# Layer-0 prologue: order of the SP loads, and interleaving of token norms with the modulation products on ScalarE and VectorE

A Trainium2 kernel in raw Bass, reviewed for correctness before it was run.

## The reference

~~~python
import math
import jax, jax.numpy as jnp
from jax import lax
import numpy as np
D_MODEL = 1024
BATCH = 1
SEQ = 512
DEPTH = 2
GRID_W = 64
CTX_LEN = 256
N_MIXERS = 4
EPS = 1e-6
ROPE_BASE = 10000.0
FOURIER_GROUPS = 8
DIFF_HEADS = 8
DIFF_HEAD_DIM = 64
DIFF_Q_BLOCK = 128
SSD_D_INNER = 2 * D_MODEL
SSD_HEAD_DIM = 64
SSD_HEADS = SSD_D_INNER // SSD_HEAD_DIM
SSD_STATE = 128
SSD_GROUPS = 8
SSD_CONV = 5
SSD_CONV_DIM = SSD_D_INNER + 2 * SSD_GROUPS * SSD_STATE
SSD_IN_DIM = SSD_D_INNER + SSD_CONV_DIM + 2 * SSD_HEADS
HGRN_HEAD_DIM = 128
HGRN_HEADS = D_MODEL // HGRN_HEAD_DIM
SCAN_CHUNK = 64
PEER_HEADS = 8
PEER_N_KEYS = 128
PEER_EXPERTS = PEER_N_KEYS ** 2
PEER_KEY_DIM = 256
PEER_TOPK = 16
PEER_BLOCK = 128
kernel_name = "hybrid_prefix_dit_fnet_diffattn_ssd_hgrn2_peer"
def rmsnorm(x, g):
    xf = x.astype(jnp.float32)
    y = xf * lax.rsqrt(jnp.mean(xf * xf, -1, keepdims=True) + EPS)
    return (y * g.astype(jnp.float32)).astype(x.dtype)
def group_rmsnorm(x, g, groups):
    shp = x.shape
    xf = x.astype(jnp.float32).reshape(*shp[:-1], groups, shp[-1] // groups)
    xf = xf * lax.rsqrt(jnp.mean(xf * xf, -1, keepdims=True) + EPS)
    return (xf.reshape(shp) * g.astype(jnp.float32)).astype(x.dtype)
def modulate(h, shift, scale):
    return h * (1 + scale) + shift
def axial_rope_tables(length, head_dim):
    rows = length // GRID_W
    row = jnp.repeat(jnp.arange(rows), GRID_W).astype(jnp.float32)
    col = jnp.tile(jnp.arange(GRID_W), rows).astype(jnp.float32)
    nf = head_dim // 4
    freqs = ROPE_BASE ** (-jnp.arange(nf, dtype=jnp.float32) / nf)
    ang = jnp.stack([row[:, None] * freqs, col[:, None] * freqs], axis=1)
    return jnp.cos(ang), jnp.sin(ang)
def apply_axial_rope(x, cos, sin):
    shp = x.shape
    nf = shp[-1] // 4
    xr = x.astype(jnp.float32).reshape(*shp[:-1], 2, 2, nf)
    bshape = (shp[1],) + (1,) * (x.ndim - 3) + (2, nf)
    c, s = cos.reshape(bshape), sin.reshape(bshape)
    xa, xb = xr[..., 0, :], xr[..., 1, :]
    out = jnp.stack([xa * c - xb * s, xb * c + xa * s], axis=-2)
    return out.reshape(shp).astype(x.dtype)
def depthwise_conv_centred(x, w, b):
    pad = (w.shape[0] - 1) // 2
    y = lax.conv_general_dilated(x, w[:, None, :].astype(x.dtype), window_strides=(1,),
                                 padding=[(pad, pad)], dimension_numbers=('NWC', 'WIO', 'NWC'),
                                 feature_group_count=x.shape[-1])
    return y + b
def chunked_gated_scan(q, k, v, log_f, s0, with_output):
    B, L, H, K = k.shape
    V = v.shape[-1]
    Q = SCAN_CHUNK
    nc = L // Q
    def chunks(a):
        return a.reshape(B, nc, Q, *a.shape[2:]).swapaxes(0, 1)
    causal = jnp.tril(jnp.ones((Q, Q), bool))
    scalar_decay = log_f.shape[-1] == 1
    def body(S, inp):
        qc, kc, vc, gc = inp
        cs = jnp.cumsum(gc.astype(jnp.float32), axis=1)
        last = cs[:, -1]
        k_to_end = kc * jnp.exp(last[:, None] - cs)
        S_new = jnp.exp(last)[..., None] * S + jnp.einsum('bjhk,bjhv->bhkv', k_to_end, vc)
        if not with_output:
            return S_new, None
        seg = cs[:, :, None] - cs[:, None, :]
        decay = jnp.exp(jnp.where(causal[None, :, :, None, None], seg, -jnp.inf))
        if scalar_decay:
            w = jnp.einsum('bihk,bjhk->bijh', qc, kc) * decay[..., 0]
        else:
            w = jnp.einsum('bihk,bjhk,bijhk->bijh', qc, kc, decay)
        o = (jnp.einsum('bijh,bjhv->bihv', w, vc)
             + jnp.einsum('bihk,bhkv->bihv', qc * jnp.exp(cs), S))
        return S_new, o
    s_end, o = lax.scan(body, s0, (chunks(q), chunks(k), chunks(v), chunks(log_f)))
    if with_output:
        o = o.swapaxes(0, 1).reshape(B, L, H, V)
    return s_end, o
def context_then_latent_scan(ctx_in, lat_in, reverse, ctx_out):
    flip = (lambda a: jnp.flip(a, axis=1)) if reverse else (lambda a: a)
    qc, kc, vc, gc = [flip(a) for a in ctx_in]
    ql, kl, vl, gl = [flip(a) for a in lat_in]
    B, _, H, K = kc.shape
    s0 = jnp.zeros((B, H, K, vc.shape[-1]), jnp.float32)
    s_ctx, oc = chunked_gated_scan(qc, kc, vc, gc, s0, ctx_out)
    _, ol = chunked_gated_scan(ql, kl, vl, gl, s_ctx, True)
    return (flip(oc) if ctx_out else None), flip(ol)
def fourier_mixer(hc, hl, w_out, ctx_out):
    def mix(h):
        B, L, _ = h.shape
        hg = h.astype(jnp.float32).reshape(B, L, FOURIER_GROUPS, D_MODEL // FOURIER_GROUPS)
        f = jnp.fft.fft2(hg, axes=(1, 3), norm='ortho').real
        return f.reshape(B, L, D_MODEL).astype(h.dtype) @ w_out
    return (mix(hc) if ctx_out else None), mix(hl)
def diff_attention_mixer(hc, hl, w_in, lam, sub_g, w_out, depth_idx, ctx_out):
    H, Dh = DIFF_HEADS, DIFF_HEAD_DIM
    lam_init = 0.8 - 0.6 * math.exp(-0.3 * depth_idx)
    lamf = lam.astype(jnp.float32)
    lam_full = jnp.exp(jnp.sum(lamf[0] * lamf[1])) - jnp.exp(jnp.sum(lamf[2] * lamf[3])) + lam_init
    scale = Dh ** -0.5
    def proj(h):
        B, L, _ = h.shape
        q, k, v = jnp.split(h @ w_in, 3, axis=-1)
        return (q.reshape(B, L, H, 2, Dh) * scale, k.reshape(B, L, H, 2, Dh), v.reshape(B, L, H, 2 * Dh))
    qc, kc, vc = proj(hc)
    ql, kl, vl = proj(hl)
    B, L = hl.shape[:2]
    cos, sin = axial_rope_tables(L, Dh)
    ql, kl = apply_axial_rope(ql, cos, sin), apply_axial_rope(kl, cos, sin)
    keys = jnp.concatenate([kl, kc], axis=1)
    vals = jnp.concatenate([vl, vc], axis=1)
    def attend(q, k, v):
        s = jnp.einsum('bqhcd,bkhcd->bhcqk', q, k).astype(jnp.float32)
        p = jax.nn.softmax(s, axis=-1)
        a = p[:, :, 0] - lam_full * p[:, :, 1]
        return jnp.einsum('bhqk,bkhv->bqhv', a.astype(v.dtype), v)
    nb = L // DIFF_Q_BLOCK
    qb = ql.reshape(B, nb, DIFF_Q_BLOCK, H, 2, Dh).swapaxes(0, 1)
    ob = lax.map(lambda q: attend(q, keys, vals), qb)
    ol = ob.swapaxes(0, 1).reshape(B, L, H, 2 * Dh)
    def finish(o):
        o = rmsnorm(o, sub_g) * (1 - lam_init)
        return o.reshape(*o.shape[:2], H * 2 * Dh) @ w_out
    return (finish(attend(qc, kc, vc)) if ctx_out else None), finish(ol)
def ssd_mixer(hc, hl, w_in, conv_w, conv_b, a_log, dt_bias, d_skip, norm_g, w_out, ctx_out):
    a = -jnp.exp(a_log.astype(jnp.float32))
    rep = SSD_HEADS // SSD_GROUPS
    def project(h):
        B, L, _ = h.shape
        z, xbc, dt = jnp.split(h @ w_in, [SSD_D_INNER, SSD_D_INNER + SSD_CONV_DIM], axis=-1)
        xbc = jax.nn.silu(depthwise_conv_centred(xbc, conv_w, conv_b))
        xs, bm, cm = jnp.split(xbc, [SSD_D_INNER, SSD_D_INNER + SSD_GROUPS * SSD_STATE], axis=-1)
        xs = xs.reshape(B, L, SSD_HEADS, SSD_HEAD_DIM)
        bm = jnp.repeat(bm.reshape(B, L, SSD_GROUPS, SSD_STATE), rep, axis=2)
        cm = jnp.repeat(cm.reshape(B, L, SSD_GROUPS, SSD_STATE), rep, axis=2)
        dt = jax.nn.softplus(dt.astype(jnp.float32).reshape(B, L, 2, SSD_HEADS) + dt_bias.astype(jnp.float32))
        dirs = [(cm, bm * dt[:, :, d, :, None], xs, (dt[:, :, d] * a[d])[..., None]) for d in range(2)]
        return z, xs, dirs
    zc, xsc, dirs_c = project(hc)
    zl, xsl, dirs_l = project(hl)
    oc_f, ol_f = context_then_latent_scan(dirs_c[0], dirs_l[0], False, ctx_out)
    oc_b, ol_b = context_then_latent_scan(dirs_c[1], dirs_l[1], True, ctx_out)
    def finish(o, xs, z):
        B, L = o.shape[:2]
        y = o + xs.astype(jnp.float32) * d_skip.astype(jnp.float32)[:, None]
        y = y.reshape(B, L, SSD_D_INNER).astype(z.dtype)
        y = group_rmsnorm(y * jax.nn.silu(z), norm_g, SSD_GROUPS)
        return y @ w_out
    yc = finish(oc_f + oc_b, xsc, zc) if ctx_out else None
    return yc, finish(ol_f + ol_b, xsl, zl)
def hgrn2_mixer(hc, hl, w_in, lb, norm_g, w_out, ctx_out):
    lbh = lb.reshape(HGRN_HEADS, HGRN_HEAD_DIM)
    def project(h):
        B, L, _ = h.shape
        q, f_fw, f_bw, i_, g = jnp.split(h @ w_in, 5, axis=-1)
        heads = lambda t: t.reshape(B, L, HGRN_HEADS, HGRN_HEAD_DIM)
        q, v = heads(jax.nn.silu(q)), heads(i_)
        dirs = []
        for f_raw in (f_fw, f_bw):
            f = lbh + (1 - lbh) * jax.nn.sigmoid(heads(f_raw).astype(jnp.float32))
            dirs.append((q, 1 - f, v, jnp.log(f)))
        return g, dirs
    gc, dirs_c = project(hc)
    gl, dirs_l = project(hl)
    oc_f, ol_f = context_then_latent_scan(dirs_c[0], dirs_l[0], False, ctx_out)
    oc_b, ol_b = context_then_latent_scan(dirs_c[1], dirs_l[1], True, ctx_out)
    def finish(o, g):
        B, L = o.shape[:2]
        o = group_rmsnorm(o.reshape(B, L, D_MODEL).astype(g.dtype), norm_g, HGRN_HEADS)
        return (o * jax.nn.silu(g)) @ w_out
    yc = finish(oc_f + oc_b, gc) if ctx_out else None
    return yc, finish(ol_f + ol_b, gl)
def peer_ffn(h, w_q, keys, u, v):
    T, D = h.shape
    q = (h @ w_q).reshape(T, PEER_HEADS, 2, PEER_KEY_DIM // 2)
    s = jnp.einsum('thcd,hcnd->thcn', q, keys).astype(jnp.float32)
    sv, si = lax.top_k(s, PEER_TOPK)
    cand = sv[:, :, 0, :, None] + sv[:, :, 1, None, :]
    best, pos = lax.top_k(cand.reshape(T, PEER_HEADS, PEER_TOPK * PEER_TOPK), PEER_TOPK)
    idx1 = jnp.take_along_axis(si[:, :, 0], pos // PEER_TOPK, axis=-1)
    idx2 = jnp.take_along_axis(si[:, :, 1], pos % PEER_TOPK, axis=-1)
    expert = (idx1 * PEER_N_KEYS + idx2).reshape(T, PEER_HEADS * PEER_TOPK)
    gate = jax.nn.softmax(best, axis=-1).reshape(T, PEER_HEADS * PEER_TOPK)
    nb = T // PEER_BLOCK
    def block(args):
        hb, eb, gb = args
        act = jax.nn.gelu(jnp.einsum('tkd,td->tk', u[eb], hb), approximate=False)
        return jnp.einsum('tk,tkd->td', (gb * act).astype(hb.dtype), v[eb])
    out = lax.map(block, (h.reshape(nb, PEER_BLOCK, D), expert.reshape(nb, PEER_BLOCK, -1),
                          gate.reshape(nb, PEER_BLOCK, -1)))
    return out.reshape(T, D)
def setup_inputs(seed: int = 0) -> dict:
    key = jax.random.key(seed)
    ks = iter(jax.random.split(key, 40))
    D = D_MODEL
    def nrm(shape, scale):
        return jax.random.normal(next(ks), shape, jnp.float32) * scale
    def n_of(kind):
        return len(range(kind, DEPTH, N_MIXERS))
    nA, nB, nC, nD = n_of(0), n_of(1), n_of(2), n_of(3)
    dt0 = jnp.exp(jax.random.uniform(next(ks), (nC, 2, SSD_HEADS), jnp.float32,
                                     math.log(1e-3), math.log(1e-1)))
    return {
        "x": nrm((BATCH, SEQ, D), 1.0),
        "c": nrm((BATCH, D), 1.0),
        "ctx": nrm((BATCH, CTX_LEN, D), 1.0),
        "c_ctx": nrm((D,), 1.0),
        "w_mod": nrm((DEPTH, D, 6 * D), 0.5 * D ** -0.5),
        "b_mod": nrm((DEPTH, 6 * D), 0.02),
        "norm_g": 1.0 + nrm((DEPTH, 2, D), 0.02),
        "four_w_out": nrm((nA, D, D), D ** -0.5),
        "diff_w_in": nrm((nB, D, 3 * D), D ** -0.5),
        "diff_lam": nrm((nB, 4, DIFF_HEAD_DIM), 0.1),
        "diff_norm_g": 1.0 + nrm((nB, 2 * DIFF_HEAD_DIM), 0.02),
        "diff_w_out": nrm((nB, D, D), D ** -0.5),
        "ssd_w_in": nrm((nC, D, SSD_IN_DIM), D ** -0.5),
        "ssd_conv_w": nrm((nC, SSD_CONV, SSD_CONV_DIM), SSD_CONV ** -0.5),
        "ssd_conv_b": nrm((nC, SSD_CONV_DIM), 0.02),
        "ssd_a_log": jnp.log(jax.random.uniform(next(ks), (nC, 2, SSD_HEADS), jnp.float32, 1.0, 16.0)),
        "ssd_dt_bias": dt0 + jnp.log(-jnp.expm1(-dt0)),
        "ssd_d": 1.0 + nrm((nC, SSD_HEADS), 0.1),
        "ssd_norm_g": 1.0 + nrm((nC, SSD_D_INNER), 0.02),
        "ssd_w_out": nrm((nC, SSD_D_INNER, D), SSD_D_INNER ** -0.5),
        "hgrn_w_in": nrm((nD, D, 5 * D), D ** -0.5),
        "hgrn_lb": nrm((DEPTH, D), 0.1),
        "hgrn_norm_g": 1.0 + nrm((nD, D), 0.02),
        "hgrn_w_out": nrm((nD, D, D), D ** -0.5),
        "peer_wq": nrm((DEPTH, D, PEER_HEADS * PEER_KEY_DIM), D ** -0.5),
        "peer_keys": nrm((DEPTH, PEER_HEADS, 2, PEER_N_KEYS, PEER_KEY_DIM // 2), (PEER_KEY_DIM // 2) ** -0.5),
        "peer_u": nrm((DEPTH, PEER_EXPERTS, D), D ** -0.5),
        "peer_v": nrm((DEPTH, PEER_EXPERTS, D), 0.25),
        "final_g": 1.0 + nrm((D,), 0.02),
    }
def reference(x, c, ctx, c_ctx, w_mod, b_mod, norm_g, four_w_out, diff_w_in, diff_lam, diff_norm_g,
              diff_w_out, ssd_w_in, ssd_conv_w, ssd_conv_b, ssd_a_log, ssd_dt_bias, ssd_d, ssd_norm_g,
              ssd_w_out, hgrn_w_in, hgrn_lb, hgrn_norm_g, hgrn_w_out, peer_wq, peer_keys, peer_u, peer_v,
              final_g):
    B, L, D = x.shape
    C = ctx.shape[1]
    lower_bounds = jnp.cumsum(jax.nn.softmax(hgrn_lb.astype(jnp.float32), axis=0), axis=0)
    lower_bounds = lower_bounds - lower_bounds[0]
    xl, xc = x, ctx
    for i in range(DEPTH):
        last = i == DEPTH - 1
        kind, j = i % N_MIXERS, i // N_MIXERS
        mod_l = (jax.nn.silu(c) @ w_mod[i] + b_mod[i])[:, None, :]
        mod_c = (jax.nn.silu(c_ctx) @ w_mod[i] + b_mod[i])[None, None, :]
        sh1_l, sc1_l, ga1_l, sh2_l, sc2_l, ga2_l = jnp.split(mod_l, 6, axis=-1)
        sh1_c, sc1_c, ga1_c, sh2_c, sc2_c, ga2_c = jnp.split(mod_c, 6, axis=-1)
        hl = modulate(rmsnorm(xl, norm_g[i, 0]), sh1_l, sc1_l)
        hc = modulate(rmsnorm(xc, norm_g[i, 0]), sh1_c, sc1_c)
        ctx_out = not last
        if kind == 0:
            yc, yl = fourier_mixer(hc, hl, four_w_out[j], ctx_out)
        elif kind == 1:
            yc, yl = diff_attention_mixer(hc, hl, diff_w_in[j], diff_lam[j], diff_norm_g[j],
                                          diff_w_out[j], i, ctx_out)
        elif kind == 2:
            yc, yl = ssd_mixer(hc, hl, ssd_w_in[j], ssd_conv_w[j], ssd_conv_b[j], ssd_a_log[j],
                               ssd_dt_bias[j], ssd_d[j], ssd_norm_g[j], ssd_w_out[j], ctx_out)
        else:
            yc, yl = hgrn2_mixer(hc, hl, hgrn_w_in[j], lower_bounds[i], hgrn_norm_g[j],
                                 hgrn_w_out[j], ctx_out)
        xl = xl + ga1_l * yl
        hl = modulate(rmsnorm(xl, norm_g[i, 1]), sh2_l, sc2_l)
        if last:
            xl = xl + ga2_l * peer_ffn(hl.reshape(B * L, D), peer_wq[i], peer_keys[i],
                                       peer_u[i], peer_v[i]).reshape(B, L, D)
        else:
            xc = xc + ga1_c * yc
            hc = modulate(rmsnorm(xc, norm_g[i, 1]), sh2_c, sc2_c)
            tokens = jnp.concatenate([hl.reshape(B * L, D), hc.reshape(B * C, D)], axis=0)
            out = peer_ffn(tokens, peer_wq[i], peer_keys[i], peer_u[i], peer_v[i])
            xl = xl + ga2_l * out[:B * L].reshape(B, L, D)
            xc = xc + ga2_c * out[B * L:].reshape(B, C, D)
    return rmsnorm(xl, final_g)
_drawn_inputs = setup_inputs
def setup_inputs(seed=0):
    import zlib
    import numpy as np
    out = dict(_drawn_inputs(seed))
    spreads = {}
    factors = {'norm_g': 5.468, 'diff_lam': 2.69, 'diff_norm_g': 24.586, 'final_g': 7.412}
    for name, (base, spread) in spreads.items():
        noise = np.random.default_rng([zlib.crc32(name.encode()), seed]).standard_normal(out[name].shape)
        drawn = base * np.exp(spread * noise) if base else spread * noise
        out[name] = __import__('jax').numpy.asarray(drawn.astype(out[name].dtype))
    for name, factor in factors.items():
        out[name] = (out[name] * factor).astype(out[name].dtype)
    return out
~~~

## The kernel before

This version passed the check below.

Parts that the change does not touch are left out, as marked.

~~~python
import math
import concourse.bass as bass
from concourse import mybir
P = 128
D = 1024
KD = D // P
SEQ, CTX = 512, 256
LT, CT = SEQ // P, CTX // P
NT = LT + CT
GRID_W = 64
GROUPS = 8
HEADS, HEAD_DIM = 8, 64
ROPE_BASE = 10000.0
PEER_HEADS = 8
N_KEYS = 128
EXPERTS = N_KEYS * N_KEYS
TOPK = 16
EPS = 1e-6
LAM_INIT = 0.8 - 0.6 * 0.7408182206817179
SLOTS = 8
BATCH = 2
BATCHES = TOPK // BATCH
AHEAD_UNITS = 20
DIAGS = 4
SINGLE = 16
LOWEST = -3.0e38
EARLY = 4
LATE = 12 - EARLY
IN_STEPS = 5
LATE_SUMS = [1] * 11 + [0, 6, 4, 1, 1, 1]
X_AT = 0
MOD2_AT = 6144
H_AT = 18432
F_GAIN_AT = 12288
F_ROW_AT = 13312
F_AB_AT = 13312
F_EXTRA_AT = 13312
F_JUNK_AT = 15360
F_COLS_AT = 17024
F_Z_AT = 20200
F_Z2_AT = 26344
F_MINUS_AT = (26344, 26856)
F_DFT_L_AT = 27368
F_DFT_C_AT = 28136
F_DFT_G_AT = 28392
F_PLUS_AT = (28800, 54224)
F_SP64_AT = 29312
F_LATE_W_AT = (29672, 31720, 18152)
F_ONES_AT = 33768
F_C64_AT = 33896
F_SPEC_AT = 34280
F_GA1_AT = 34536
F_WMOD_AT = 36584
F_LOW_AT = (50920, 42728)
F_HIGH_AT = (44776, 38632)
F_SUM_AT = (36584, 40680)
F_YC_AT = 46824
F_YS_AT = 48360
F_W64_AT = 49896
F_LATE_ACC_AT = 53200
F_EVEN_AT = (55248, 55760)
# ... lines 62 to 65 left out
A_COLS_AT = 17536
A_KT_AT = 18152
A_V_AT = 24296
A_QT_AT = 30440
A_HT_AT = (6144, 8192, 9216, 10240)
A_HT2_AT = 49896
A_XN3_AT = 48872
A_ROW_AT = 34536
A_W_AT = (53200, 34536)
A_ROPE_AT = 55248
A_ROT_AT = 16512
A_TMP_AT = 17024
A_XN2_AT = 4096
A_SQ_AT = 42728
A_WQ0_AT = (48872, 44776)
A_KEYS0_AT = 51944
A_LAM_AT = 17280
A_PROB_AT = 36584
A_PROBT_AT = 41192
A_WO_AT = (34536, 35560, 9216, 11264, 4096, 53200, 54224, 55248)
A_GAIN1_AT = 7168
A_GA1_AT = 50920
A_YTMP_AT = 13312
SUM_AT = (7168, 5120)
HCUR_AT = 12288
HNEXT_AT = 13312
H3_AT = 8192
PHT_AT = 14336
DIAG_AT = 15360
IDX_AT = 15872
GATE_AT = 16192
QT1_AT = 16512
Q_AT = 16768
CAND_AT = 17024
PIDENT_AT = 17664
SMALL_AT = 17792
KEYS_AT = 18152
WQ_AT = 20200
WQ_PLACES = ([20200 + 2048 * h for h in range(8)],
             [53200, 20200, 22248, 24296, 26344, 28392, 34536, 30440])
RING_AT = 36584
LAST_G_AT = 9216
PERS_AT = 52968
ARENA = 56272
def build(nc, x, cc, w_mod0, w_early1, w_late1, b_mod, norm_g, cols, four_w, diff_w_in, diff_lam, diff_g, diff_w_out, peer_wq,
          keys_t, experts, final_g, dft_l, dft_c, dft_g, rope, four_w64, ident, iota, out):
    F32, U32 = mybir.dt.float32, mybir.dt.uint32
    ALU, ACT, AX = mybir.AluOpType, mybir.ActivationFunctionType, mybir.AxisListType
    A = nc.alloc_sbuf_tensor("arena", [P, ARENA], F32)
    PS = nc.alloc_psum_tensor("ps", [P, 8 * 512], F32)
# ... lines 116 to 127 left out
    X = at(X_AT, NT, D)
# ... lines 129 to 143 left out
    def sem(name):
        if name not in sems:
            sems[name] = nc.alloc_semaphore(name)
# ... lines 147 to 152 left out
    def late_streams(i):
        return 2 if i == 0 else 1
    def late_place(i, ch, s):
        kind, half = ch // 2, ch % 2
        if kind == 2:
            return at((F_GA1_AT if i == 0 else A_GA1_AT) + s * D + half * 512, 512)
# ... lines 159 to 195 left out
    def late_load(eng, i, first=0, end=2 * LATE):
        n = f"m{i}_late_"
        for q in range(first, end):
            chunk = (w_mod0 if i == 0 else w_late1)[(EARLY if i == 0 else 0) + q // 2]
            wait(eng, n + "used", late_buffer_free(i, q))
            eng.dma_start(late_weights(i, q).rearrange("p k n -> p (k n)"),
# ... lines 202 to 233 left out
        w, a, c = late_weights(1, q)[:, k % 4, :], late_acc(1, j, 0), silu_c[:, k, 0:1]
        if k % 4 == 0:
            dve.wait_ge(*late_landed(1, q))
        if k == 0:
            wait(dve, "m1_late_spread", j - 1)
            last = nc.vector.tensor_scalar(a, w, c, None, ALU.mult)
        else:
            last = nc.vector.scalar_tensor_tensor(out=a, in0=w, scalar=c, in1=a, op0=ALU.mult, op1=ALU.add)
        if k % 4 == 3:
            last.then_inc(sem("m1_late_used"), 1)
        last = dve.drain()
        if k == KD - 1:
            last.then_inc(sem("m1_late_sum"), 1)
    def late_spread(pe, i, j):
        n = f"m{i}_late_"
        pe.wait_ge(sem(n + "sum"), j + 1)
        wait(pe, n + "read", j)
        for s in range(late_streams(i)):
            last = nc.tensor.matmul(late_bank(i, j, s), late_ones(i), late_acc(i, j, s), start=True, stop=True)
        last.then_inc(sem(n + "spread"), 1)
    def late_out(dve, i, j):
        n = f"m{i}_late_"
        ch = EARLY + j
        if j == 0:
            dve.wait_ge(sem(n + "bias"), 16 * (1 + 4 * late_streams(i)))
        dve.wait_ge(sem(n + "spread"), j + 1)
        for s in range(late_streams(i)):
            last = nc.vector.tensor_tensor(late_place(i, ch, s), late_place(i, ch, s), late_bank(i, j, s), ALU.add)
        last.then_inc(sem(n + "read"), 1)
        if ch // 2 == 4:
            dve.drain()
            for s in range(late_streams(i)):
                nc.vector.scalar_tensor_tensor(out=late_place(i, ch, s), in0=late_place(i, ch, s), scalar=1.0,
                                               in1=late_gain(i)[:, ch % 2 * 512:(ch % 2 + 1) * 512],
                                               op0=ALU.add, op1=ALU.mult)
    ORDER = list(range(NT))
    f_cols = at(F_COLS_AT, 3 * GROUPS)
    f_scale = at(F_COLS_AT + 24, GROUPS, 2)
    f_shift = at(F_COLS_AT + 40, GROUPS, 2)
    f_ident = at(PIDENT_AT, P)
    f_z = [at(F_Z_AT + D * k, D) for k in range(6)] + [at(F_Z2_AT, D)]
    f_dftL = at(F_DFT_L_AT, 768)
    f_dftC = at(F_DFT_C_AT, 2, P)
    f_dftG = at(F_DFT_G_AT, 399)
    PAIRS = ((0, 3), (1, 2), (4, 5))
    ITEMS = [(0, 0), (0, 1), (1, 0), (2, 0), (1, 1), (2, 1)]
    SPECIAL = {0: 0, 2: 32}
    YC, YS = at(F_YC_AT, 4, 3 * P), at(F_YS_AT, 4, 3 * P)
    f_c64, f_sp64 = at(F_C64_AT, 3 * P)[0:GROUPS, :], at(F_SP64_AT, 64)[0:GROUPS, :]
    f_spec = at(F_SPEC_AT, 4, 64)
    f_w64 = at(F_W64_AT, D)[0:GROUPS, :]
    f_extra = at(F_EXTRA_AT, D)[0:64, :]
    f_cols_ps = bank(3, 32)
    def f_weights(ch):
        return at(F_WMOD_AT + 4096 * ch, KD, 512)
    def f_row(ch):
        return at(F_ROW_AT + 512 * ch, 512)[0:2, :]
    def f_part(s):
        return at(F_JUNK_AT + 512 * s, 512)
    def f_ab(g):
        return at(F_AB_AT + 768 * (g % 2), 6, P)
    def f_con(g):
        return bank(2, 256)
    def f_low(half):
        return at(F_LOW_AT[half], 2048)
    def f_high(half):
        return at(F_HIGH_AT[half], 2048)
    def f_sum(half):
        return at(F_SUM_AT[half], 2048)
    def f_even_ps(i):
        return bank((0, 6)[i % 2])
    def f_odd_ps(i):
        return bank((1, 7)[i % 2])
    def f_even(i):
        return at(F_EVEN_AT[i % 2], 512)
    def f_plus(i):
        return at(F_PLUS_AT[i % 2 if i >= 2 else 0], 512)
    def f_minus(i):
        return at(F_MINUS_AT[i % 2], 512)
    def f_half(i):
        return slice(512 * ITEMS[i][1], 512 * ITEMS[i][1] + 512)
    def f_gain(i):
        return at(F_GA1_AT + PAIRS[ITEMS[i][0]][0] // LT * D, D)[:, f_half(i)]
    xt = x.rearrange("(t p) d -> p t d", p=P)
    def fourier_sp(sp):
        def tiles_in(pair):
            sp.dma_start(X[:, 2 * pair:2 * pair + 2, :], xt[:, 2 * pair:2 * pair + 2, :]).then_inc(sem(f"x_in{pair}"), 16)
        def weights_in(ch):
            sp.dma_start(at(F_WMOD_AT + 4096 * ch, 4096), w_mod0[ch]).then_inc(sem(f"mod_w{ch}"), 16)
        sp.dma_start(c_in, cc).then_inc(sem("c_in"), 16)
        tiles_in(0)
        tiles_in(1)
        weights_in(0)
        sp.dma_start(f_ident, ident).then_inc(sem("e0_tables"), 16)
        sp.dma_start(at(SMALL_AT + 340, TOPK), iota).then_inc(sem("e0_tables"), 16)
        sp.dma_start(f_cols, cols[0]).then_inc(sem("f_cols_in"), 16)
        weights_in(1)
        tiles_in(2)
        weights_in(2)
        weights_in(3)
        sp.dma_start(at(F_DFT_L_AT, 768), dft_l).then_inc(sem("dft_in"), 16)
        sp.dma_start(at(F_DFT_C_AT, 256), dft_c).then_inc(sem("dft_in"), 16)
        sp.dma_start(at(F_DFT_G_AT, 399), dft_g).then_inc(sem("dft_in"), 16)
        late_load(sp, 0, 0, 2 * (LATE - 2))
    def fourier_pool(pool):
        pool.wait_ge(sem("m0_product"), EARLY - 1)
        late_tables(pool, 0)
        pool.wait_ge(sem("m0_product"), EARLY)
        pool.wait_ge(sem("m0_part"), 1)
        for half in range(2):
            for part, place in enumerate((f_low(half), f_high(half))):
                o = 4096 * half + 2048 * part
                pool.dma_start(place, four_w[:, o:o + 2048]).then_inc(sem(f"wout_in{half}"), 16)
        pool.dma_start(f_w64, four_w64).then_inc(sem("wout_in1"), 16)
        pool.wait_ge(sem("f_norm"), 2)
        for pair in range(3):
            pool.dma_start(X[:, 2 * pair:2 * pair + 2, :], xt[:, NT + 2 * pair:NT + 2 * pair + 2, :]
                           ).then_inc(sem("x_again"), 16)
        for half in range(2):
            pool.wait_ge(sem(f"wout_in{half}"), 32 + 16 * half)
            nc.gpsimd.tensor_tensor(f_sum(half), f_low(half), f_high(half), ALU.add)
            pool.drain()
            nc.gpsimd.tensor_tensor(f_high(half), f_low(half), f_high(half), ALU.subtract).then_inc(sem("f_fold"), 1)
    def fourier_no_sine(pool):
        pool.wait_ge(sem("f_chan_out"), 4)
        nc.gpsimd.memset(YS[:, :, 0:1], 0.0)
        nc.gpsimd.memset(YS[:, :, 256 + SPECIAL[2]:256 + SPECIAL[2] + 1], 0.0).then_inc(sem("f_fold"), 1)
    def fourier_rest(pool, i):
        pair, half = ITEMS[i]
        pool.wait_ge(sem("f_parted"), i + 1)
        if i == 0:
            pool.wait_ge(sem("x_again"), 48)
        both = ([f_plus(i)] if i >= 2 else []) + [f_minus(i)]
        tiles = PAIRS[pair][2 - len(both):]
        for a in both:
            nc.gpsimd.tensor_tensor(a, a, f_gain(i), ALU.mult)
        pool.drain()
        for t, a in zip(tiles, both):
            last = nc.gpsimd.tensor_tensor(X[:, t, f_half(i)], X[:, t, f_half(i)], a, ALU.add)
        last.then_inc(sem("f_done"), 1)
    def fourier_act(act):
        act.wait_ge(sem("c_in"), 16)
        nc.scalar.activation(silu_c.rearrange("p k s -> p (k s)"), c_in, ACT.Silu).then_inc(sem("silu"), 1)
        act.wait_ge(sem("eps"), 1)
        for lo, hi in ((0, LT), (LT, NT)):
            for t in range(lo, hi):
                act.wait_ge(sem(f"x_in{t // 2}"), 16)
                nc.scalar.activation(at(F_JUNK_AT, D), X[:, t, :], ACT.Square, accum_out=ssq[:, t:t + 1])
                nc.scalar.drain()
            nc.scalar.activation(rstd[:, lo:hi], ssq[:, lo:hi], ACT.Sqrt, scale=1.0 / D, bias=eps
                                 ).then_inc(sem("f_rms"), 1)
        for ch in range(EARLY):
            act.wait_ge(sem("m0_product"), ch + 1)
            nc.scalar.copy(f_row(ch), bank(6 + ch % 2)[0:2, :]).then_inc(sem("m0_row"), 1)
        def chan_out(q):
            act.wait_ge(sem("f_chan"), 2 * q + 2)
            nc.scalar.copy(YC[:, q, :], bank(3, 3 * P))
            nc.scalar.copy(f_spec[:, q, :].rearrange("p (s n) -> p s n", n=32),
                           bank(3)[:, 3 * P:3 * P + 2].unsqueeze(2).to_broadcast([P, 2, 32]))
            last = nc.scalar.copy(YS[:, q, :], bank(6, 3 * P))
            if q == 3:
                nc.scalar.copy(f_c64, bank(7)[0:GROUPS, 0:3 * P])
                last = nc.scalar.copy(f_sp64.rearrange("p (s n) -> p s n", n=32),
                                      bank(7)[0:GROUPS, 3 * P:3 * P + 2].unsqueeze(2).to_broadcast([GROUPS, 2, 32]))
            last.then_inc(sem("f_chan_out"), 1)
        act.wait_ge(sem("f_coef"), 1)
        for g in range(GROUPS):
            act.wait_ge(sem("f_token"), g + 1)
            wait(act, "f_chan", g - 1)
            ab = f_ab(g)
            first = SPECIAL[2]
            nc.scalar.activation(ab[:, 0:4, :], bank(g % 2).rearrange("p (b n) -> p b n", n=P), ACT.Copy,
                                 scale=f_scale[:, g, 0:1])
            nc.scalar.activation(ab[:, 4:6, :], f_con(g).rearrange("p (b n) -> p b n", n=P), ACT.Copy,
                                 scale=f_scale[:, g, 1:2])
            act.drain()
            nc.scalar.activation(ab[:, 0, 0:1], bank(g % 2, 1), ACT.Identity, scale=f_scale[:, g, 0:1],
                                 bias=f_shift[:, g, 0:1])
            nc.scalar.activation(ab[:, 4, first:first + 1], f_con(g)[:, first:first + 1], ACT.Identity,
                                 scale=f_scale[:, g, 1:2], bias=f_shift[:, g, 1:2]).then_inc(sem("f_parts"), 1)
            if g % 2 == 0 and g:
                chan_out(g // 2 - 1)
        chan_out(3)
    def even_out(act, i):
        act.wait_ge(sem("f_out"), i + 1)
        wait(act, "f_out_read", i - 1)
        nc.scalar.copy(f_even(i), f_even_ps(i)).then_inc(sem("f_even"), 1)
    def special_out(act):
        act.wait_ge(sem("f_special"), 1)
        for half in range(2):
            last = nc.scalar.copy(f_extra[:, 512 * half:512 * half + 512], bank(2 + half)[0:64, :])
        last.then_inc(sem("f_extra"), 1)
    def fourier_dve(dve):
        nc.vector.memset(eps, EPS).then_inc(sem("eps"), 1)
        nc.vector.memset(late_ones(0), 1.0)
        nc.vector.memset(pick, 0.0)
        dve.drain()
        nc.vector.memset(pick[:, 0:1], 1.0)
        nc.vector.memset(pick[:, 3:4], 1.0)
        for lo, hi in ((0, LT), (LT, NT)):
            for t in range(lo, hi, 2):
                dve.wait_ge(sem(f"x_in{t // 2}"), 16)
            dve.wait_ge(sem("f_rms"), 1 if lo == 0 else 2)
            nc.vector.reciprocal(rstd[:, lo:hi], rstd[:, lo:hi])
            dve.drain()
            half = (hi - lo) // 2
            for t in range(lo, lo + half):
                nc.vector.tensor_scalar(f_z[t], X[:, t, :], rstd[:, t:t + 1], None, ALU.mult)
            dve.drain()
            for t in range(lo + half, hi):
                nc.vector.scalar_tensor_tensor(out=f_z[t], in0=X[:, t, :], scalar=rstd[:, t:t + 1], in1=f_z[t - half],
                                               op0=ALU.mult, op1=ALU.subtract)
            dve.drain()
            for t in range(lo, lo + half):
                last = nc.vector.scalar_tensor_tensor(out=f_z[t], in0=X[:, t + half, :],
                                                      scalar=rstd[:, t + half:t + half + 1], in1=f_z[t],
                                                      op0=ALU.mult, op1=ALU.add)
            if lo == 0:
                dve.drain()
                nc.vector.tensor_tensor(f_z[6], f_z[0], f_z[1], ALU.subtract)
                dve.drain()
                last = nc.vector.tensor_tensor(f_z[0], f_z[0], f_z[1], ALU.add)
            last.then_inc(sem("f_norm"), 1)
        dve.wait_ge(sem(f"mod_w{EARLY - 1}"), 16)
        for k in range(KD // 2, KD):
            for s in range(2):
                a, w, c = f_part(s), f_weights(EARLY - 1)[:, k, :], silu_c[:, k, s:s + 1]
                if k == KD // 2:
                    last = nc.vector.tensor_scalar(a, w, c, None, ALU.mult)
                else:
                    last = nc.vector.scalar_tensor_tensor(out=a, in0=w, scalar=c, in1=a, op0=ALU.mult, op1=ALU.add)
            if k < KD - 1:
                dve.drain()
        last.then_inc(sem("m0_part"), 1)
        dve.wait_ge(sem("f_cols_in"), 16)
        dve.wait_ge(sem("m0_cols"), 1)
        sums = f_cols_ps.rearrange("p (c g s) -> p c g s", c=2, s=2)
        for c, dst in enumerate((f_shift, f_scale)):
            nc.vector.tensor_tensor(dst, sums[:, c, :, :],
                                    f_cols[:, GROUPS * c:GROUPS * (c + 1)].unsqueeze(2).to_broadcast([P, GROUPS, 2]),
                                    ALU.add)
        dve.drain()
        nc.vector.scalar_tensor_tensor(out=f_scale, in0=f_scale, scalar=1.0,
                                       in1=f_cols[:, 2 * GROUPS:3 * GROUPS].unsqueeze(2).to_broadcast([P, GROUPS, 2]),
                                       op0=ALU.add, op1=ALU.mult)
        for s, n in enumerate((SEQ, CTX)):
            nc.vector.tensor_scalar(f_shift[:, :, s], f_shift[:, :, s], float(math.sqrt(n / P)), None, ALU.mult)
        dve.drain().then_inc(sem("f_coef"), 1)
        for j in range(LATE - 3):
            late_sum(dve, 0, 2 * j)
            late_sum(dve, 0, 2 * j + 1)
            if j >= 1:
                late_out(dve, 0, j - 1)
        dve.drain()
        for i in range(2):
            fourier_parts(dve, i)
            fourier_first(dve, i)
        late_sum(dve, 0, 2 * (LATE - 3))
        late_out(dve, 0, LATE - 4)
        late_sum(dve, 0, 2 * (LATE - 3) + 1)
        dve.wait_ge(sem("f_extra"), 1)
        for i in range(2):
            fourier_special(dve, i).then_inc(sem("f_parted"), 1)
        late_out(dve, 0, LATE - 3)
        dve.drain()
    def fourier_parts(dve, i):
        dve.wait_ge(sem("f_even"), i + 1)
        wait(dve, "f_done", i - 1 if i >= 2 else 0)
        nc.vector.tensor_tensor(f_plus(i), f_even(i), f_odd_ps(i), ALU.add)
        last = nc.vector.tensor_tensor(f_minus(i), f_even(i), f_odd_ps(i), ALU.subtract)
        last.then_inc(sem("f_out_read"), 1)
        last = dve.drain()
        if i >= 2:
            if ITEMS[i][0] in SPECIAL:
                fourier_special(dve, i)
                last = dve.drain()
            last.then_inc(sem("f_parted"), 1)
    def fourier_special(dve, i):
        p = SPECIAL[ITEMS[i][0]]
        return nc.vector.tensor_copy(f_minus(i)[p:p + 1, :], f_extra[p:p + 1, f_half(i)])
    def fourier_first(dve, i):
        if i == 0:
            dve.wait_ge(sem("x_again"), 48)
        nc.vector.tensor_tensor(f_plus(i), f_plus(i), f_gain(i), ALU.mult)
        dve.drain()
        nc.vector.tensor_tensor(X[:, 0, f_half(i)], X[:, 0, f_half(i)], f_plus(i), ALU.add).then_inc(sem("f_first"), 1)
        dve.drain()
    def fourier_pe(pe):
        def product(ch):
            pe.wait_ge(sem(f"mod_w{ch}"), 16)
            wait(pe, "m0_row", ch - 1)
            end = KD // 2 if ch == EARLY - 1 else KD
            for k in range(end):
                last = nc.tensor.matmul(bank(6 + ch % 2)[0:2, :], silu_c[:, k, :], f_weights(ch)[:, k, :],
                                        start=(k == 0), stop=(k == end - 1))
            last.then_inc(sem("m0_product"), 1)
        def columns(ch):
            pe.wait_ge(sem("m0_row"), ch + 1)
            for b in range(4):
                o = 2 * (4 * ch + b)
                last = nc.tensor.matmul(f_cols_ps[:, o:o + 2], f_row(ch)[:, b * P:(b + 1) * P], f_ident[0:2, 0:2],
                                        start=True, stop=(ch < EARLY - 1))
                if ch == EARLY - 1:
                    if b == 0:
                        pe.wait_ge(sem("m0_part"), 1)
                    for s in range(2):
                        last = nc.tensor.matmul(f_cols_ps[:, o:o + 2], f_part(s)[:, b * P:(b + 1) * P],
                                                pick[:, 2 * s:2 * s + 2], start=False, stop=(s == 1))
            if ch == EARLY - 1:
                last.then_inc(sem("m0_cols"), 1)
        def token_transform(g):
            wait(pe, "f_parts", g - 1)
            for o, n, z, tab, first, end in ((0, P, 0, 0, True, True), (P, P, 6, P, True, True),
                                             (2 * P, 2 * P, 2, 2 * P, True, False), (2 * P, 2 * P, 3, 4 * P, False, True)):
                nc.tensor.matmul(bank(g % 2)[:, o:o + n], f_z[z][:, g * P:(g + 1) * P], f_dftL[:, tab:tab + n],
                                 start=first, stop=end)
            if g >= 2:
                channel_transform(g - 2)
            if g == 0:
                pe.wait_ge(sem("f_norm"), 2)
            wait(pe, "f_parts", g)
            for r in range(2):
                last = nc.tensor.matmul(f_con(g)[:, r * P:(r + 1) * P], f_z[LT + r][:, g * P:(g + 1) * P],
                                        f_dftC[:, r, :], start=True, stop=True)
            last.then_inc(sem("f_token"), 1)
# ... lines 559 to 619 left out
    KT = at(A_KT_AT, NT, HEADS, P)
    def v_of(t):
        return at(A_V_AT + D * t, D)
    QT = at(A_QT_AT, LT, HEADS, P)
# ... lines 624 to 626 left out
    a_cols_ps = bank(4, 32)
    rope_sb = at(A_ROPE_AT, LT, 2, 64)
    FIRST, FIFTH, LAST = ORDER[:4], LT, LT + 1
    RING_CHUNKS = [6, 7, 8, 9, 10, 11]
    STEPS = ([(c, t) for c in range(12) for t in (FIRST if c < 8 else FIRST + [FIFTH])]
             + [(4, FIFTH), (5, FIFTH), (6, FIFTH), (4, LAST), (5, LAST), (6, LAST), (7, FIFTH), (7, LAST)]
             + [(c, LAST) for c in range(8, 12)])
    N_FIRST = 52
    PRODUCTS = 8
    SIDE = 31
    LATER = 42
# ... lines 638 to 651 left out
    def beside_sp(sp):
        sp.dma_start(a_cols, cols[1]).then_inc(sem("a_tables_in"), 16)
        for c in range(PRODUCTS):
            if c < 6:
                sp.wait_ge(sem("e0_q"), (NT - 1) * PEER_HEADS + 1 + c)
                if c == 5:
                    sp.dma_start(at(A_ROPE_AT, LT * 128), rope).then_inc(sem("a_tables_in"), 16)
            else:
                sp.wait_ge(sem("m1_product"), c - 5)
# ... lines 661 to 668 left out
    def mod_product(pe, c):
        pe.wait_ge(sem(f"mod_w{c}"), 32 if c < EARLY else 16)
        wait(pe, "m1_row", c - 1)
        w = m_weights(c).rearrange("p (k n) -> p k n", n=256)
# ... lines 673 to 676 left out
    def mod_columns(pe):
        pe.wait_ge(sem("m1_row"), PRODUCTS)
        pe.wait_ge(sem("e0_s_read"), NT * PEER_HEADS)
        for b in range(2 * KD):
            last = nc.tensor.matmul(a_cols_ps[:, 2 * b:2 * b + 2], a_row(b // 2)[:, b % 2 * P:(b % 2 + 1) * P],
                                    ident_sb[0:2, 0:2], start=True, stop=True)
        last.then_inc(sem("m1_cols"), 1)
    def mod_row_out(act, c):
        act.wait_ge(sem("m1_product"), c + 1)
        nc.scalar.copy(a_row(c), bank(2 + 3 * (c % 2), 256)[0:2, :]).then_inc(sem("m1_row"), 1)
    def mod_coefficients(dve):
        dve.wait_ge(sem("a_tables_in"), 32)
# ... lines 689 to 699 left out
    def token_square(act, t, junk):
        nc.scalar.activation(junk, X[:, t, :], ACT.Square, accum_out=ssq[:, t:t + 1])
        act.drain()
    def token_roots(act, lo, hi):
        nc.scalar.activation(rstd[:, lo:hi], ssq[:, lo:hi], ACT.Sqrt, scale=1.0 / D, bias=eps
                             ).then_inc(sem("a_rms"), 1)
    def token_scale(dve, t, xn):
# ... lines 707 to 712 left out
    def token_out(act, i, t, ps):
        act.wait_ge(sem("a_tr"), i + 1)
        s = t // LT
        for k in range(KD):
            last = nc.scalar.activation(a_tokens(t)[:, k, :], ps[:, k * P:(k + 1) * P], ACT.Identity,
# ... lines 718 to 749 left out
    def step_place(act, i):
# ... lines 751 to 753 left out
        dst, h0 = (QT, 2 * c) if c < 4 else (KT, 2 * (c - 4))
        nc.scalar.copy(dst[:, t, h0:h0 + 2, :], bank(4 + n % 2, 256).rearrange("p (q n) -> p q n", n=P)
                       ).then_inc(sem("p_turn_out"), 1)
    def step_rotate(dve, i):
# ... lines 758 to 765 left out
        rot = at(A_ROT_AT + 256 * (n % 2), 256)
        if t >= LT:
            nc.vector.tensor_copy(rot, src).then_inc(sem("p_read"), 1)
            dve.drain().then_inc(sem("p_rot"), 1)
# ... lines 770 to 811 left out
    def beside_act(act, u, b):
        if u in (SIDE, SIDE + 1) and b in (2, 3, 5, 6):
            mod_row_out(act, 4 * (u - SIDE) + (2, 3, 5, 6).index(b))
        if u == SIDE + 2 and b == 0:
            act.wait_ge(sem("e0_x_out"), 4)
            for t in FIRST:
                token_square(act, t, xn_first)
            token_roots(act, 0, NT)
        if u == SIDE + 2 and b in (3, 4, 6, 7):
            i = (3, 4, 6, 7).index(b)
# ... lines 822 to 834 left out
    def beside_dve(dve, u, b):
        if u == SIDE + 2 and b == 0:
            mod_coefficients(dve)
        if u == SIDE + 2 and b in (1, 2, 4, 5):
            i = (1, 2, 4, 5).index(b)
            if i == 0:
                dve.wait_ge(sem("a_rms"), 1)
                nc.vector.reciprocal(rstd[:, 0:NT], rstd[:, 0:NT])
                dve.drain()
            wait(dve, "a_tr", i)
# ... lines 845 to 855 left out
    K = SEQ + CTX
    roots = norms[:, 0:HEADS * LT]
    first_totals = norms[:, HEADS * LT:2 * HEADS * LT]
    root_eps = norms[:, 2 * HEADS * LT:3 * HEADS * LT]
    lam_in = at(A_LAM_AT, 256)
    UNITS = [(h, m) for m in range(LT) for h in range(HEADS)]
    HALF = NT // 2
    turn_ps, o_ps = bank(6, HALF * P), bank(7, P)
    V_NORM, V_OUT, V_QUERY, V_KEYS = 11, 13, 18, 20
    PLACES = 36
    REAL = [p for p in range(PLACES) if p not in (V_NORM, V_OUT, V_QUERY, V_KEYS)]
    LAM_STEP = 6
# ... lines 868 to 873 left out
    def probT(i):
        return at(A_PROBT_AT + K * (i % 2), NT, P)
    def total_of(i, c):
        return zsum[:, i % 2:i % 2 + 1] if c else first_totals[:, i:i + 1]
# ... lines 878 to 907 left out
    def attention_pe(pe, first_tile_begin, first_tile_rest, second_query):
# ... lines 909 to 930 left out
        def scores(i):
            h, m = UNITS[i]
            place_free(pe, REAL[i] - 2)
            for c, lo, hi in ((0, 0, 4), (1, 0, 2), (1, 2, 6), (0, 4, 6)):
                if (c, lo) == (0, 4):
                    pe.wait_ge(sem("t_shared"), i + 1)
                last = nc.tensor.matmul(by_tile(score_ps(i)[:, c * K + lo * P:c * K + hi * P]),
                                        QT[64 * c:64 * c + 64, m, h, :], KT[64 * c:64 * c + 64, lo:hi, h, :],
                                        start=True, stop=True)
                if (c, lo) == (1, 0):
                    last.then_inc(sem("t_shared"), 1)
            last.then_inc(sem("t_scores"), 1)
# ... lines 943 to 950 left out
        def mix(i):
# ... lines 952 to 954 left out
            if i == 0:
                pe.wait_ge(sem("m1_late_read"), IN_STEPS)
            for k in range(NT):
                mm = nc.tensor.matmul(o_ps, v_of(k)[:, h * P:(h + 1) * P], probT(i)[:, k, :],
                                      start=(k == 0), stop=(k == NT - 1))
            mm.then_inc(sem("t_mix"), 1)
        pe.wait_ge(sem("p_turn_out"), turned(len(STEPS)))
# ... lines 962 to 1029 left out
    def attention_act(act, first_tile, second_copy):
        token_square(act, LAST, xn_last)
        token_roots(act, LAST, NT)
        for i in range(N_FIRST, len(STEPS)):
            if i == N_FIRST + 1:
# ... lines 1035 to 1046 left out
        def values_out(i):
# ... lines 1048 to 1050 left out
            nc.scalar.activation(SQ(i), o_ps, ACT.Square).then_inc(sem("t_sq"), 1)
            nc.scalar.copy(OT(i), o_ps).then_inc(sem("t_oT"), 1)
        act.wait_ge(sem("t_lam_sum"), 1)
        nc.scalar.activation(lam[:, 2:4], lam[:, 0:2], ACT.Exp).then_inc(sem("t_lam_exp"), 1)
        exponentials(0)
        done = 0
        for p in range(PLACES):
            if p + 1 in REAL:
                exponentials(REAL.index(p + 1))
            if p in REAL:
                i = REAL.index(p)
                wait(act, "t_mix", i - 1)
                for r in range(2):
                    act.wait_ge(sem("t_turn"), 2 * i + r + 1)
                    nc.scalar.copy(probT(i)[:, HALF * r:HALF * (r + 1), :],
                                   turn_ps.rearrange("p (k n) -> p k n", n=P)).then_inc(sem("t_turn_out"), 1)
            if done < sum(1 for v in REAL if v < p):
# ... lines 1068 to 1088 left out
    def attention_dve(dve, first_tile, second_keys):
        nc.vector.memset(late_ones(1), 1.0)
        dve.wait_ge(sem("a_rms"), 3)
        nc.vector.reciprocal(rstd[:, LAST:NT], rstd[:, LAST:NT])
        dve.drain()
        token_scale(dve, LAST, xn_last)
# ... lines 1095 to 1123 left out
        for p in range(PLACES):
# ... lines 1125 to 1133 left out
            first_tile(dve, p)
        square_roots(dve, 2, LT)
        late_out(dve, 1, LATE - 2)
        late_out(dve, 1, LATE - 1)
# ... lines 1138 to 1162 left out
    def peer(layer, order):
        n_ = f"e{layer}_"
        BOTH = {"dots": NT * PEER_HEADS * TOPK, "idx": NT * PEER_HEADS, "gates": NT * PEER_HEADS,
                "expo": NT * PEER_HEADS, "best": NT * PEER_HEADS, "rms": NT, "h": NT, "hT": NT}
        def S(name):
            return sem("e_" + name if name in BOTH else n_ + name)
# ... lines 1169 to 1175 left out
        slots = units * TOPK
        past = layer * NT * PEER_HEADS * TOPK // SLOTS
        hT = at(PHT_AT, KD, P)
        diag = at(DIAG_AT, DIAGS, P)
# ... lines 1180 to 1189 left out
        SLOT_ORDER = list(range(SLOTS)) if layer else [7, 3, 4, 0, 1, 2, 5, 6]
        F_OUT_READY = (0, 0, 4, 4, 6)
# ... lines 1192 to 1219 left out
        OUT_HALVES = {(0, 3): (1, 0), (0, 11): (1, 1), (1, 6): (2, 0), (1, 14): (2, 1), (2, 8): (3, 0), (2, 15): (3, 1)}
# ... lines 1221 to 1225 left out
        ADDED = [0]
# ... lines 1227 to 1253 left out
        def mod_of(t, kind):
            return mod_row(MOD2_AT, kind, order[t] // LT)
        def q_product(pe, r):
            head = r % PEER_HEADS
# ... lines 1258 to 1281 left out
        def copy_q(act, r):
            W(act, "q", r + 1)
            W(act, "qT", r)
            nc.scalar.copy(q_sb, q_ps).then_inc(S("q_out"), 1)
        def copy_qT(act, r):
            W(act, "qT", r + 1)
            W(act, "scores", r)
            nc.scalar.copy(at(QT1_AT, 256), qT_ps).then_inc(S("qT_out"), 1)
        def gate_exp(act, r):
            W(act, "best", r + 1)
# ... lines 1292 to 1360 left out
        def norm_act(act, t):
# ... lines 1362 to 1364 left out
            if t == 1 and layer:
                act.wait_ge(sem("t_done"), LT)
            if t == 1 and layer == 0:
                act.wait_ge(sem("m0_late_spread"), LATE)
# ... lines 1369 to 1389 left out
        def copy_h(act, t):
            W(act, "hT", t + 1)
            nc.scalar.copy(at(PHT_AT, D), hT_ps(t)).then_inc(S("hT_out"), 1)
        def first_tile_begin(pe, v):
            if v == V_NORM:
# ... lines 1395 to 1489 left out
        NORM_ACT = {3: 1, 10: 2, 17: 3, 21: 4, 25: 5} if layer == 0 else {4: 1, 10: 2, 18: 3}
        NORM_DVE = {3: 1, 11: 2, 17: 3, 21: 4, 25: 5} if layer == 0 else {4: 1, 11: 2, 19: 3}
        TURN = {5: 1, 13: 2, 18: 3, 22: 4, 26: 5} if layer == 0 else {5: 1, 13: 2, 21: 3}
# ... lines 1493 to 1499 left out
        def pe_unit(pe, u):
# ... lines 1501 to 1503 left out
            if layer and u == PEER_HEADS:
                pe.wait_ge(sem("t_y_out"), LT)
            r = scored(u)
            for j in range(TOPK):
# ... lines 1508 to 1662 left out
        def gathers(pool):
            for n in range(slots):
# ... lines 1665 to 1669 left out
                if layer and n == 4 * TOPK:
                    pool.wait_ge(sem("t_done"), LT)
                    load_wq(pool, 0)
                if layer and n == 3:
                    pool.wait_ge(sem("t_sum"), LT)
                if layer and n == 4:
                    W(pool, "q", 2)
# ... lines 1677 to 1790 left out
        def second_layer():
            with nc.Block() as block:
                @block.sync
                def _(sp):
# ... lines 1795 to 1798 left out
                    for h in range(2, 6):
                        load_wq(sp, h)
                    sp.wait_ge(sem("t_done"), LT)
                    for h in (6, 7):
                        load_wq(sp, h)
                    sp.dma_start(at(LAST_G_AT, D), final_g.to_broadcast([P, D])).then_inc(sem("final_g_in"), 16)
                    for t in range(LT):
                        sp.wait_ge(sem("l_done"), t + 1)
                        sp.dma_start(out[t * P:(t + 1) * P, :], y_of(t)).then_inc(sem("stored"), 16)
                    sp.wait_ge(sem("stored"), 16 * LT)
                @block.gpsimd
                def _(pool):
# ... lines 1811 to 1852 left out
def kernel(**inputs):
# ... lines 1854 to 1856 left out
    g = {k: np.asarray(v) for k, v in inputs.items()}
    def dft(n, m, norm):
        a = 2.0 * np.pi * ((np.arange(n)[:, None] * np.arange(m)[None, :]) % n) / n
        return np.cos(a) * norm, np.sin(a) * norm
    def residue(n, r):
        step = n // P
        a = 2.0 * np.pi * ((np.arange(P)[:, None] * (step * np.arange(P)[None, :] + r)) % n) / n
        norm = 1.0 / np.sqrt(n * (D // GROUPS))
        return np.cos(a) * norm, np.sin(a) * norm
    h = P // 2
    (c0, s0), (c1, s1), (c2, s2), (_, _) = [residue(SEQ, r) for r in range(4)]
# ... lines 1868 to 1898 left out
    sin = np.concatenate([-np.sin(row), np.sin(row), -np.sin(col), np.sin(col)], 1)
    rope = np.stack([cos, sin], 1)[order].reshape(LT, P, 128).transpose(1, 0, 2).reshape(P, -1).astype(np.float32)
    four = g["four_w_out"][0].reshape(4, 2, P, 2, 512)
    low, high = four[:, :, 0:h], np.zeros((4, 2, h, 2, 512), np.float32)
# ... lines 1903 to 1907 left out
    arrays = {
# ... lines 1909 to 1921 left out
        "iota": np.tile(np.arange(TOPK, dtype=np.float32), (P, 1)),
# ... lines 1923 to 1925 left out
    t = {k: nc.dram_tensor(k, v.shape, mybir.dt.from_np(v.dtype), kind="ExternalInput").ap() for k, v in arrays.items()}
    out = nc.dram_tensor("out", (SEQ, D), mybir.dt.float32, kind="ExternalOutput").ap()
# ... lines 1928 to 1934 left out
~~~

## The change

The start of the Fourier layer is bound by its input loads, so the modulation weights are brought forward and the context tokens, needed later, move behind them. ScalarE copies out the first two product rows between the latent and the context norms, so the PE products are not held up by the last token load. VectorE normalizes the latent tiles, computes its half of the fourth modulation chunk while the context tiles arrive, and only then normalizes the context tiles. The arithmetic stays the same.

~~~diff
--- before.py
+++ after.py
@@ -320,18 +320,18 @@
             sp.dma_start(X[:, 2 * pair:2 * pair + 2, :], xt[:, 2 * pair:2 * pair + 2, :]).then_inc(sem(f"x_in{pair}"), 16)
         def weights_in(ch):
             sp.dma_start(at(F_WMOD_AT + 4096 * ch, 4096), w_mod0[ch]).then_inc(sem(f"mod_w{ch}"), 16)
         sp.dma_start(c_in, cc).then_inc(sem("c_in"), 16)
+        weights_in(0)
         tiles_in(0)
         tiles_in(1)
-        weights_in(0)
+        weights_in(1)
         sp.dma_start(f_ident, ident).then_inc(sem("e0_tables"), 16)
         sp.dma_start(at(SMALL_AT + 340, TOPK), iota).then_inc(sem("e0_tables"), 16)
         sp.dma_start(f_cols, cols[0]).then_inc(sem("f_cols_in"), 16)
-        weights_in(1)
-        tiles_in(2)
         weights_in(2)
         weights_in(3)
+        tiles_in(2)
         sp.dma_start(at(F_DFT_L_AT, 768), dft_l).then_inc(sem("dft_in"), 16)
         sp.dma_start(at(F_DFT_C_AT, 256), dft_c).then_inc(sem("dft_in"), 16)
         sp.dma_start(at(F_DFT_G_AT, 399), dft_g).then_inc(sem("dft_in"), 16)
         late_load(sp, 0, 0, 2 * (LATE - 2))
@@ -381,11 +381,11 @@
                 nc.scalar.activation(at(F_JUNK_AT, D), X[:, t, :], ACT.Square, accum_out=ssq[:, t:t + 1])
                 nc.scalar.drain()
             nc.scalar.activation(rstd[:, lo:hi], ssq[:, lo:hi], ACT.Sqrt, scale=1.0 / D, bias=eps
                                  ).then_inc(sem("f_rms"), 1)
-        for ch in range(EARLY):
-            act.wait_ge(sem("m0_product"), ch + 1)
-            nc.scalar.copy(f_row(ch), bank(6 + ch % 2)[0:2, :]).then_inc(sem("m0_row"), 1)
+            for ch in range(EARLY // 2) if lo == 0 else range(EARLY // 2, EARLY):
+                act.wait_ge(sem("m0_product"), ch + 1)
+                nc.scalar.copy(f_row(ch), bank(6 + ch % 2)[0:2, :]).then_inc(sem("m0_row"), 1)
         def chan_out(q):
             act.wait_ge(sem("f_chan"), 2 * q + 2)
             nc.scalar.copy(YC[:, q, :], bank(3, 3 * P))
             nc.scalar.copy(f_spec[:, q, :].rearrange("p (s n) -> p s n", n=32),
@@ -429,9 +429,9 @@
         nc.vector.memset(pick, 0.0)
         dve.drain()
         nc.vector.memset(pick[:, 0:1], 1.0)
         nc.vector.memset(pick[:, 3:4], 1.0)
-        for lo, hi in ((0, LT), (LT, NT)):
+        def norm(lo, hi):
             for t in range(lo, hi, 2):
                 dve.wait_ge(sem(f"x_in{t // 2}"), 16)
             dve.wait_ge(sem("f_rms"), 1 if lo == 0 else 2)
             nc.vector.reciprocal(rstd[:, lo:hi], rstd[:, lo:hi])
@@ -453,8 +453,9 @@
                 nc.vector.tensor_tensor(f_z[6], f_z[0], f_z[1], ALU.subtract)
                 dve.drain()
                 last = nc.vector.tensor_tensor(f_z[0], f_z[0], f_z[1], ALU.add)
             last.then_inc(sem("f_norm"), 1)
+        norm(0, LT)
         dve.wait_ge(sem(f"mod_w{EARLY - 1}"), 16)
         for k in range(KD // 2, KD):
             for s in range(2):
                 a, w, c = f_part(s), f_weights(EARLY - 1)[:, k, :], silu_c[:, k, s:s + 1]
@@ -464,8 +465,9 @@
                     last = nc.vector.scalar_tensor_tensor(out=a, in0=w, scalar=c, in1=a, op0=ALU.mult, op1=ALU.add)
             if k < KD - 1:
                 dve.drain()
         last.then_inc(sem("m0_part"), 1)
+        norm(LT, NT)
         dve.wait_ge(sem("f_cols_in"), 16)
         dve.wait_ge(sem("m0_cols"), 1)
         sums = f_cols_ps.rearrange("p (c g s) -> p c g s", c=2, s=2)
         for c, dst in enumerate((f_shift, f_scale)):
~~~

## The check

The check is the build for the chip, then a run in the instruction-level simulator with its race detector on. The run must end, and the outputs must be finite and agree with the reference within bounds. The ways it can end:

A. it passes
B. a data race: two accesses to the same memory (SBUF, PSUM or DRAM) that nothing orders, a PSUM bank conflict among them
C. a semaphore race: a wait that different increments can meet, or an increment or clear that is not ordered with a wait and can change what the wait sees
D. deadlock or hang: instructions wait on each other for ever, whether the build finds the cycle, the simulator stops, or the run times out
E. NaN or inf turns up in an output or on the way
F. wrong values: finite, but they differ from the reference by more than the check allows
G. a read of memory that was never written or still holds another tile's data, or an access out of bounds
H. the build refuses the kernel: no space, an operand or instruction that the hardware rules do not allow, or a check of the builder such as low-precision accumulation
I. the chip stops the program with an error

## The review, before the run

**Least trusted: the scratch at `F_JUNK_AT`.** Two engines use it.
- ScalarE writes the discarded squares there: `nc.scalar.activation(at(F_JUNK_AT, D), X[:, t, :], ACT.Square, ...)`. That is floats 15360 to 16384 on every partition.
- VectorE accumulates its half of chunk 3 there: `f_part(s)` is `at(F_JUNK_AT + 512 * s, 512)`. That is 15360 to 15872 and 15872 to 16384, exactly the same bytes.

Before the change, both norm passes preceded the partial products on VectorE. The wait `dve.wait_ge(sem("f_rms"), 1 if lo == 0 else 2)` had therefore reached 2. ScalarE raises `f_rms` to 2 only after the squares of tiles 4 and 5, so all six junk writes preceded the first write of `f_part`.

After the change, VectorE runs `norm(0, LT)`, which waits for `f_rms` at 1, then waits for `mod_w3`, then writes `f_part`. The wait for `f_rms` at 2 has moved behind `m0_part`, into `norm(LT, NT)`.

ScalarE's squares of tiles 4 and 5 wait for `m0_product` at 2 and for `x_in2`. Neither comes from VectorE's partial products, and ScalarE never waits on `m0_part`. As the Trainium skill's architecture page says, engines run their own streams and only semaphores order them. Here there is no edge in either direction, so the writes conflict.

The timing makes the overlap real. `tiles_in(2)` is now queued directly after `weights_in(3)` and is 1 MiB, roughly 3 us at HBM rate. VectorE's eight fp32 operations over 512 columns take about 0.7 us each, roughly 5.5 us in all. ScalarE's square of 1024 columns takes about 1 us and can start while the sums are running. It would replace a running sum by squares, or land between a write of `a` and its next read as `in1=a`. The PE would then read bad values in `columns(3)` and the scale columns would be wrong. The race detector should stop the run before any comparison of values.

**Progress.** ScalarE's rows 0 and 1 need products 0 and 1, which need `silu`, `mod_w0` and `mod_w1`. `silu` is issued first on ScalarE. Product 2 waits for `m0_row` at 1. The second `f_rms` needs only `x_in2` and product 1. Rows 2 and 3 follow. `m0_part` needs `mod_w3` and the first norm. No cycle appears in the visible code.

**Counts.** `m0_row` still gets four increments in channel order, `f_rms` two, `f_norm` two, `m0_part` one. Each DMA semaphore keeps its total, since the loads are only permuted.

**PSUM.** Products alternate between banks 6 and 7, and `wait(pe, "m0_row", ch - 1)` still guards reuse. `f_cols_ps` in bank 3 is untouched.

**Other arena places.** `f_row` ends at 15360, just below the junk. `f_z` spans 20200 to 27368. Chunk 3's weights at 48872 to 52968 are overwritten by Pool's loads only after `m0_product` at 4 and `m0_part`.

**X reload.** Pool waits for `f_norm` at 2, which still follows the last reads of X by both engines.

**rstd and ssq.** Passes use columns 0 to 3 and 4 to 5, each gated by its own `f_rms` value.

**Read of `f_part` by the PE.** `columns(3)` waits for `m0_row` at 4 and for `m0_part`, so it comes after both writers. That orders the reader but not the two writers against each other.

**Numerics, shapes, dtypes.** Operations are unchanged. `silu_c` is ready before VectorE uses it, because ScalarE issues it before the squares that lead to `f_rms`.

A separate junk tile for the context squares, or a VectorE wait for `f_rms` at 2 before `f_part`, would close the hole.

Chances: A 4%, B 89%, C 1%, D 2%, E 0.5%, F 2.5%, G 0.5%, H 0.5%, I 0%.

Forecast: B.

## The result

The version failed with a data race.

~~~text
RaceCondition: Single-core race (core 0)
WRITE(arena) without proper synchronization with prior op WRITE(arena) which is DVE instruction #19, but this WRITE is only synchronized with DVE instructions through #1.
Prior Instruction I-13638 : DVE TensorScalarPtr out=[dt.float32@arena_set+15360:[[56272, 128], [1, 512]]] in=[dt.float32@arena_set+51944:[[56272, 128], [1, 512]], dt.float32@arena_set+52980:[[56272, 128], [1, 1]], dt.float32@arena_set+15360:[[56272, 128], [1, 512]]] op0=AluOpType.mult reverse0=False op1=AluOpType.add reverse1=False apply_transpose=False is_tensor_scalar_addr=False is_scalar_tensor_tensor=True is_tensor_tensor_scan=False negate_second_output=False 
Current Instruction I-7597 : ACT Activation wait:S[x_in2]>=16 out=[dt.float32@arena_set+15360:[[56272, 128], [1, 1024]], dt.float32@arena_set+53004:[[56272, 128], [1, 1]]] in=[dt.float32@arena_set+4096:[[56272, 128], [1, 1024]], 0, 1, 0] func=ActivationFunctionType.Square 
~~~

## The repair

A later version passed the same check. Against the failing version:

~~~diff
--- before.py
+++ after.py
@@ -283,19 +283,19 @@
     f_spec = at(F_SPEC_AT, 4, 64)
     f_w64 = at(F_W64_AT, D)[0:GROUPS, :]
     f_extra = at(F_EXTRA_AT, D)[0:64, :]
     f_cols_ps = bank(3, 32)
     def f_weights(ch):
         return at(F_WMOD_AT + 4096 * ch, KD, 512)
     def f_row(ch):
         return at(F_ROW_AT + 512 * ch, 512)[0:2, :]
     def f_part(s):
-        return at(F_JUNK_AT + 512 * s, 512)
+        return at(F_PLUS_AT[1] + 512 * s, 512)
     def f_ab(g):
         return at(F_AB_AT + 768 * (g % 2), 6, P)
     def f_con(g):
         return bank(2, 256)
     def f_low(half):
         return at(F_LOW_AT[half], 2048)
     def f_high(half):
         return at(F_HIGH_AT[half], 2048)
     def f_sum(half):
~~~

## Why

**The fault.** Two engines use floats 15360 to 16384 of the arena as scratch, and the change moved the wait that ordered ScalarE's last two writes before VectorE's to a place behind VectorE's writes.
- ScalarE discards its squares there: `nc.scalar.activation(at(F_JUNK_AT, D), X[:, t, :], ACT.Square, accum_out=ssq[:, t:t + 1])`.
- VectorE keeps the two running sums of chunk 3 there: `return at(F_JUNK_AT + 512 * s, 512)`.

Before the change, both trips of `for lo, hi in ((0, LT), (LT, NT))` preceded the sums on VectorE. The second trip waited for `f_rms` at 2, and ScalarE raises that only after the squares of tiles 4 and 5. All six squares therefore came before the first write of `f_part`.

The change splits that loop into `norm(0, LT)` and `norm(LT, NT)` and puts the sums between them. The waits ahead of the sums are now `x_in0`, `x_in1`, `f_rms` at 1 and `mod_w3`, which cover tiles 0 to 3 and loads. In the other direction, ScalarE's squares of tiles 4 and 5 wait for `m0_product` at 2 and `x_in2`, and neither depends on VectorE's sums.

**How the message comes about.** The addresses identify both parties.
- The prior operand starts at 51944. Chunk 3 starts at 36584 + 3 × 4096 = 48872, and the difference of 3072 is 6 × 512, so this is trip `k = 6`. The output at 15360 is `f_part(0)`, so `s = 0`.
- Counted without drains and waits, VectorE issues five memsets, then nine operations in `norm(0, LT)` (one reciprocal, two scalings, two differences, two sums, then a subtract and an add). The trips for `k = 4` and `k = 5` are numbers 15 to 18, so `k = 6, s = 0` is number 19, as the tool says.
- The current instruction reads X at 4096, which is tile 4, and waits on `x_in2`.
- "Synchronized with DVE instructions through #1" matches `act.wait_ge(sem("eps"), 1)`, since the memset of `eps` is the first VectorE instruction.

In the simulator the square came after the write of `k = 6, s = 0`. It covers the bytes of both running sums and, if the tool names the latest prior write, comes before `k = 7` would read them.

**Parts of the change.** Moving the sums ahead of the second norm removes the order. Loading tiles 4 and 5 after chunk 3, and copying rows 0 and 1 before their squares, push those squares later and so towards the sums. Neither adds an edge from VectorE to ScalarE. Whether the detector would report the moved sums with the old load order is not run.

**The repair.** One line changes: `return at(F_PLUS_AT[1] + 512 * s, 512)`. The sums now occupy 54224 to 55248, which no longer overlaps the junk at 15360 to 16384. This cures the fault, because the two writers share no bytes and need no order between them. The overlap the change sought is kept.

The new place is free for long enough in the visible code. `f_plus` uses 54224 only for odd items from 3 on. VectorE writes those after it has waited for `m0_cols`, which the PE raises after its last read of `f_part`. `F_EVEN_AT` starts at 55248, exactly where `f_part` ends. The size of `late_acc` at 53200 stands in left-out lines, as do the later uses of `A_W_AT`, `A_WO_AT` and `WQ_PLACES`, whose places may reach these bytes. The passing run is what speaks for those.

**Not settled.** The run stopped at the race, so no wrong value was observed.

## On a chip

It can do harm on a chip as well: the Trainium skill's architecture page says the engines run in parallel and only semaphores order them, and warns that unsynchronised access to the same memory is a real hazard. By the code, squares landing over a running sum would reach `columns(3)` and spoil the scale columns of groups 4 to 7, silently and depending on timing. No run on a chip is shown.

## The review in hindsight

The review was right in letter, place and mechanism. The deciding step was to compute both ranges, floats 15360 to 16384, and then ask which wait had ordered them: "The wait for `f_rms` at 2 has moved behind `m0_part`, into `norm(LT, NT)`." It then looked for an edge in the other direction and found that ScalarE's waits on `m0_product` and `x_in2` give none.

Its timing argument, that tiles 4 and 5 land while the sums run, agrees with the tool: the square of tile 4 met the sums at `k = 6`. That argument was not needed for the letter, since the missing edge alone makes the race.

Of its two proposed remedies, a separate place matches the repair in kind, though the repair moved the sums and left the junk alone. The other, a wait for `f_rms` at 2 before `f_part`, would restore the old order but make the sums wait for the context squares again. It is not run.

## What to carry to other kernels

When a block of work is moved ahead of a wait, list every buffer the block touches and ask which of them that wait was protecting, including buffers the wait was not written for. Output that nobody reads, such as the elementwise result beside an accumulator output, is still a write and needs an owner for its bytes. Compare address ranges as numbers, since two names can cover the same bytes. Giving one writer a free range can remove such a conflict without losing the overlap; the new range's other users have to be checked in the same way.
